# A change to a kernel

A Trainium2 kernel in raw Bass. Each change is traced through the code before it is run; then its result is given, and at the end why.

## The inputs

From the reference program:

~~~python
D_MODEL = 1024
BATCH = 1
SEQ = 512
DEPTH = 1
DEC_BATCH = 1
DEC_SEQ = 64
PAST_LEN = 256
CHUNK = 64
QBLOCK = 128
HEAD_DIM = 64
A_HEADS = 8
A_KV_HEADS = 2
IDX_HEADS = 8
IDX_DIM = 64
B_HEADS = 4
TOPK_MAX = 256
D_FF = -(-8 * D_MODEL // (3 * 256)) * 256
ROPE_THETA = 10000.0
EPS = 1e-6
A_WIDTH = A_HEADS * HEAD_DIM
A_KV_WIDTH = A_KV_HEADS * HEAD_DIM
IDX_Q_WIDTH = IDX_HEADS * IDX_DIM
B_QK_WIDTH = B_HEADS * 2 * HEAD_DIM
B_V_WIDTH = B_HEADS * 2 * HEAD_DIM
IN_SPLITS = (A_WIDTH, A_KV_WIDTH, A_KV_WIDTH, IDX_Q_WIDTH, IDX_DIM, IDX_HEADS,
             B_QK_WIDTH, B_QK_WIDTH, B_V_WIDTH, D_MODEL, D_MODEL)
IN_COLS = sum(IN_SPLITS)
SPLIT_POINTS = tuple(sum(IN_SPLITS[:i + 1]) for i in range(len(IN_SPLITS) - 1))
IDX_SCALE = (IDX_HEADS * IDX_DIM) ** -0.5
ATTN_SCALE = HEAD_DIM ** -0.5
kernel_name = 'hybrid_dsa_diff_stream_encoder_step'
_drawn_inputs = setup_inputs
def setup_inputs(seed: int = 0) -> dict:
    key = jax.random.key(seed)
    ks = jax.random.split(key, 32)
    D = D_MODEL
    def nrm(k, shape, scale):
        return jax.random.normal(k, shape, jnp.float32) * scale
    return {
        'x_prompt': nrm(ks[0], (BATCH, SEQ, D), 1.0),
        'x_sample': nrm(ks[1], (DEC_BATCH, DEC_SEQ, D), 1.0),
        'cache_a_k': nrm(ks[2], (DEPTH, DEC_BATCH, PAST_LEN, A_KV_HEADS, HEAD_DIM), 1.0),
        'cache_a_v': nrm(ks[3], (DEPTH, DEC_BATCH, PAST_LEN, A_KV_HEADS, HEAD_DIM), 1.0),
        'cache_idx_k': nrm(ks[4], (DEPTH, DEC_BATCH, PAST_LEN, IDX_DIM), 1.0),
        'cache_b_k': nrm(ks[5], (DEPTH, DEC_BATCH, PAST_LEN, B_HEADS, 2, HEAD_DIM), 1.0),
        'cache_b_v': nrm(ks[6], (DEPTH, DEC_BATCH, PAST_LEN, B_HEADS, 2 * HEAD_DIM), 1.0),
        'c_prompt': nrm(ks[7], (BATCH, D), 1.0),
        'c_sample': nrm(ks[8], (DEC_BATCH, D), 1.0),
        'w_ada': nrm(ks[9], (DEPTH, D, 6 * D), 0.5 * D ** -0.5),
        'b_ada': nrm(ks[10], (DEPTH, 6 * D), 0.02),
        'g_pre_mix': 1.0 + nrm(ks[11], (DEPTH, D), 0.05),
        'g_post_mix': 1.0 + nrm(ks[12], (DEPTH, D), 0.05),
        'g_pre_ffn': 1.0 + nrm(ks[13], (DEPTH, D), 0.05),
        'g_post_ffn': 1.0 + nrm(ks[14], (DEPTH, D), 0.05),
        'w_in': nrm(ks[15], (DEPTH, D, IN_COLS), D ** -0.5),
        'lam_q1': nrm(ks[16], (DEPTH, HEAD_DIM), 0.1),
        'lam_k1': nrm(ks[17], (DEPTH, HEAD_DIM), 0.1),
        'lam_q2': nrm(ks[18], (DEPTH, HEAD_DIM), 0.1),
        'lam_k2': nrm(ks[19], (DEPTH, HEAD_DIM), 0.1),
        'w_o_a': nrm(ks[20], (DEPTH, A_WIDTH, D), A_WIDTH ** -0.5),
        'w_o_b': nrm(ks[21], (DEPTH, B_V_WIDTH, D), B_V_WIDTH ** -0.5),
        'w_out': nrm(ks[22], (DEPTH, D, D), D ** -0.5),
        'w_gate': nrm(ks[23], (DEPTH, D, D_FF), D ** -0.5),
        'w_up': nrm(ks[24], (DEPTH, D, D_FF), D ** -0.5),
        'w_down': nrm(ks[25], (DEPTH, D_FF, D), D_FF ** -0.5),
    }
def setup_inputs(seed=0):
    import zlib
    import numpy as np
    out = dict(_drawn_inputs(seed))
    spreads = {}
    factors = {'g_post_mix': 3.707, 'g_pre_ffn': 2.902, 'g_post_ffn': 3.882}
    for name, (base, spread) in spreads.items():
        noise = np.random.default_rng([zlib.crc32(name.encode()), seed]).standard_normal(out[name].shape)
        drawn = base * np.exp(spread * noise) if base else spread * noise
        out[name] = __import__('jax').numpy.asarray(drawn.astype(out[name].dtype))
    for name, factor in factors.items():
        out[name] = (out[name] * factor).astype(out[name].dtype)
    return out
~~~

## The kernel

This version passes the check below. Parts that the changes do not touch are left out, as marked.

~~~python
import math
from contextlib import ExitStack
import numpy as np
import concourse.bass as bass
from concourse import mybir
F32 = mybir.dt.float32
F32R = mybir.dt.float32r
ALU = mybir.AluOpType
ACT = mybir.ActivationFunctionType
AX = mybir.AxisListType
P = 128
D = 1024
KC = D // P
NS, NP_ = 64, 512
T = NS + NP_
# ... lines 16 to 43 left out
MBOFF = [sum(NKEY[:i]) for i in range(5)]
NG = 8
# ... lines 46 to 55 stand in the diff
RES_ORDER = (0, 1, 3, 2, 4, 6, 5, 7)
def plan():
    ch = [("ada", n, q) for n in range(4) for q in range(4)]
# ... lines 59 to 70 stand in the diff
C_GU = C_OUT + KC
C_DN = C_GU + 2 * FC
AT = {c: i for i, c in enumerate(CH)}
IN_RING = [i for i, c in enumerate(CH) if c[0] != "v"]
# ... lines 75 to 78 left out
KT_AT = {c: i for i, c in enumerate(KTILES)}
N_KI = ROPE_AT[("qi", 3)] + 1
def ring(c):
    return RING_AT[c] if c < C_OUT else c - KC
# ... lines 83 to 85 left out
def slot(c):
    return ring(c) % RING
def raw_slot(c):
    return (c - N_ADA0) % RAW
def split_after(c):
    r = ring(c)
    last = [IN_RING[i] if i < len(IN_RING) else i + KC for i in (r + RING - 1, r + RING)]
    return range(last[0] + 1, last[1] + 1)
def schedule():
# ... lines 95 to 107 left out
        topk(5)
    c = AT[("kb", 0)]
# ... lines 110 to 117 stand in the diff
        for i, u in enumerate(periods):
            for k in range(KC * i // n, KC * (i + 1) // n):
# ... lines 120 to 137 stand in the diff
        if u < NU:
            s += [("qk", u)]
        if 0 < u <= NU:
# ... lines 141 to 149 left out
        for part, half in ((fill[u][:cut], 0), (fill[u][cut:], 1)):
# ... lines 151 to 166 left out
def build(nc, a, o):
    with ExitStack() as ctx:
# ... lines 169 to 182 left out
        cstat, _ = sb("cstat", [P, KC * 4 + P - 4], F32R)
        cs4 = cstat[:, 0:KC * 4].rearrange("p (k f) -> p k f", f=4)
        row, _ = sb("row", [P, 512])
        ident, _ = sb("ident", [P, P])
        ones, _ = sb("ones", [P, P])
        ada, _ = sb("ada", [P, 48, 2])
# ... lines 189 to 207 left out
        t4, _ = sb("t4", [P, 4, 4])
# ... lines 209 to 229 left out
        oT, _ = sb("oT", [P, KC, T], F32, A0)
# ... lines 231 to 258 left out
        acc0, n = sb("acc0", [P, T], F32, n)
# ... lines 260 to 266 left out
        oth, n = sb("oth", [P, KC, T], F32R, n)
        assert n <= off_q0
        gate0, n = sb("gate0", [P, 2, T], F32, off_q0)
        otl, n = sb("otl", [P, KC, T], F32R, n)
        mt, n = sb("mt", [P, T], F32, n)
        gate1, n = sb("gate1", [P, 2, T], F32, n)
        gates = (gate0, gate1)
# ... lines 274 to 294 left out
        pj = [pb("pj0", [P, 2, 512]), pb("pj1", [P, 2, 512])]
        lg = pb("lg", [P, 2, 512])
        tb = pb("tb", [P, 512])
        pvb = pb("pvb", [P, 512])
        def sem(name):
            return ctx.enter_context(nc.semaphore(name))
# ... lines 301 to 310 left out
        w_hi = sem("w_hi")
        w_lo = sem("w_lo")
        w_lo_dve = sem("w_lo_dve")
        wv_lo = sem("wv_lo")
        ada_used = sem("ada_used")
        down_used = sem("down_used")
        pj_full = sem("pj_full")
        pj_act = sem("pj_act")
# ... lines 319 to 325 stand in the diff
        dve = sem("dve")
        ix_full, ix_relu, ix_acc = sem("ix_full"), sem("ix_relu"), sem("ix_acc")
        lam_dots, lam_exp = sem("lam_dots"), sem("lam_exp")
        qk_ready, mx_ready, e_ready, p_ready = sem("qk_ready"), sem("mx_ready"), sem("e_ready"), sem("p_ready")
        tr_ready, pt_ready, pt_used, o_ready = (sem("tr_ready"), sem("pt_ready"), sem("pt_used"),
                                                sem("o_ready"))
        on_rms, on_ready = sem("on_rms"), sem("on_ready")
        ot_hi, ot_lo = sem("ot_hi"), sem("ot_lo")
        m_ready, m_hi, m_lo = sem("m_ready"), sem("m_hi"), sem("m_lo")
        ysq_ready, acc_ready, acc_zero = sem("ysq_ready"), sem("acc_ready"), sem("acc_zero")
        y_ready, y_scaled, yr_ready = sem("y_ready"), sem("y_scaled"), sem("yr_ready")
        x1_dve, x1_pool, gg_ready = sem("x1_dve"), sem("x1_pool"), sem("gg_ready")
        f_hi, f_lo = sem("f_hi"), sem("f_lo")
        SCHED = schedule()
        takers = []
        tile_of = {}
        def tile(who, *names):
            for name in names:
# ... lines 344 to 350 stand in the diff
            if s[0] == "end":
# ... lines 352 to 359 stand in the diff
            if d + 1 < KC:
                tile("A", AT[("ga", d + 1)])
                if d == 0:
                    tile("D", ("otr", 3))
                tile("A", AT[("gb", d + 1)])
            tile("D", ("oa", d))
            tile("D", ("ob", d))
        T_OUT = len(takers)
        takers += ["A"] * KC
        tile_of["stat1"] = len(takers); takers.append("A")
        tile_of["stat2"] = len(takers); takers.append("A")
        T_GU = len(takers)
        takers += ["A", "D"] * FC
# ... lines 373 to 378 stand in the diff
            if n >= 2:
                who = takers[n - 2]
                pe.wait_ge(pj_act if who == "A" else pj_dve, taken(n - 2, who))
        SPANS = ((1, 0, NS), (0, NS, T))
        def two(ap):
# ... lines 384 to 394 stand in the diff
                eng.wait_ge(w_lo, lo_count(c))
        def wait_raw(eng, c):
            if c < N_ADA0:
                eng.wait_ge(raw0_in[c % RAW0], 16 * (c // RAW0 + 1))
            else:
                eng.wait_ge(raw_in[raw_slot(c)], 16 * ((c - N_ADA0) // RAW + 1))
        def raw_of(c):
            return raw0[:, c % RAW0, :] if c < N_ADA0 else raw[:, raw_slot(c), :]
        def wait_used(eng, c, turns=None, chunks=0):
# ... lines 404 to 413 left out
            elif CH[c][0] == "ada":
                eng.wait_ge(ada_used, sum(x[0] == "ada" for x in CH[:c + 1]))
                return
            elif CH[c][0] == "wo":
# ... lines 418 to 424 stand in the diff
        def wait_x1(eng, n, kc):
            if kc in RES_POOL:
                eng.wait_ge(x1_pool, n * len(RES_POOL) + RES_POOL.index(kc) + 1)
            else:
                eng.wait_ge(x1_dve, n * len(RES_DVE) + RES_DVE.index(kc) + 1)
# ... lines 430 to 437 left out
            return t[:, 0, :], t[:, 1, :]
        def rope_dst_free(eng, c):
# ... lines 440 to 446 stand in the diff
                if j >= 2:
                    eng.wait_ge(qk_ready, 5 * (j - 1))
            elif name == "ka":
                eng.wait_ge(qk_ready, 15)
            elif name == "qa":
                eng.wait_ge(qk_ready, 5 * (3 + j))
# ... lines 453 to 532 left out
        def _(act):
# ... lines 534 to 541 left out
            def hi_after(c):
                for x in split_after(c):
                    hi(x)
# ... lines 545 to 548 left out
            act.activation(cs4[:, :, 0:2], cf[:, :, :], ACT.Copy).then_inc(c_hi, 1)
            for c in range(RING):
# ... lines 551 to 562 stand in the diff
            for c in range(N_ADA0 - 2):
                if c == X_AFTER - RING + 1:
                    act.wait_ge(x_in, 32)
                    for kc in range(KC):
                        act.activation(sq0[:, kc, :], xt[:, kc, :], ACT.Square).then_inc(sq_ready, 1)
# ... lines 568 to 574 stand in the diff
            for kc in range(KC):
                act.wait_ge(hf_ready, kc + 1)
                act.activation(hh[:, kc, :], hf0[:, kc % 3, :], ACT.Copy).then_inc(h_hi, 1)
# ... lines 578 to 580 left out
                hi(c)
            act.wait_ge(lam_dots, 1)
# ... lines 583 to 589 stand in the diff
                    act.wait_ge(rope_o, r)
                act.activation(two(z[:, :]), pj_view(n), ACT.Copy).then_inc(pj_act, 1)
            def rope_split(c):
                name = CH[c]
# ... lines 594 to 596 left out
                if name in KT_AT:
# ... lines 598 to 601 left out
                    for m in range(2):
                        ins = act.activation(dst[:, 0, m, :], ro[:, r % 2, :], ACT.Copy, scale=hmask[:, m:m + 1])
                    ins.then_inc(rope_hi, 1)
                else:
# ... lines 606 to 612 stand in the diff
                   .then_inc(pj_act, 1)
            ix = 0
            sets = 0
            for s in SCHED:
                if s[0] == "end":
                    c = s[1]
                    if CH[c] in ROPE_AT:
                        rope_evac(c)
                    else:
                        gate(*CH[c])
# ... lines 623 to 635 stand in the diff
                    act.wait_ge(pj_act, taken(tile_of[("v", t)], "A"))
                    if t == 0:
# ... lines 638 to 671 left out
            for kc in (0, 1, 2, 4, 5, 6, 7, 3):
                if kc == 3:
                    gate("ga", 1)
                    hi_after(AT[("ga", 1)])
# ... lines 676 to 691 stand in the diff
            for d in range(KC):
                if d < KC - 1:
                    y_tile(T_OUT + d, d, sq1)
                    hi_after(C_OUT + d)
                else:
                    y_tile(T_OUT + d, d, sq1)
            rms(tile_of["stat1"], rms1, 1)
# ... lines 699 to 704 left out
            for kc in range(KC):
                act.wait_ge(hf_ready, KC + kc + 1)
                act.activation(hh2[:, kc, :], hf1[:, kc, :], ACT.Copy).then_inc(h_hi, 1)
            def hi_down(d, k):
                act.wait_ge(down_in[k], 16 * (d + 1))
                wait_used(act, C_DN + 2 * d + k - 2)
                act.activation(dhi[k][:, :], rawd[:, k, :], ACT.Copy).then_inc(w_hi, 1)
# ... lines 712 to 718 stand in the diff
                    if t == FC - 1:
                        hi_down(0, 0)
                    for k in range(2):
                        c = C_GU + 2 * t + k + RING
                        if c < C_DN:
                            act.wait_ge(raw_in[raw_slot(c)], i * 32 + 16 * ((c - N_ADA0) // RAW + 1))
                            wait_used(act, c - RING, i, 6)
                            act.activation(whi[:, slot(c), :], raw[:, raw_slot(c), :], ACT.Copy).then_inc(w_hi, 1)
# ... lines 727 to 742 left out
        def _(pool):
            pool.memset(cstat[:, :].bitcast(F32), 0.0).then_inc(consts, 1)
            pool.memset(ones[:, :], 1.0).then_inc(consts, 1)
            pool.memset(eps[:, :], EPS).then_inc(consts, 1)
            def lo(c):
                wait_raw(pool, c)
                pool.wait_ge(w_hi, c + 1)
                slot_free(pool, c)
                dst, h, src = wlo[:, slot(c), :], whi[:, slot(c), :], raw_of(c)
# ... lines 752 to 758 stand in the diff
            for kc in range(2, KC):
                pool.wait_ge(sq_ready, kc + 1)
                pool.wait_ge(acc_ready, kc - 1)
                pool.tensor_tensor(acc0[:, :], acc0[:, :], sq0[:, kc, :], ALU.add).then_inc(acc_ready, 1)
            pool.wait_ge(rstd_ready, 1)
            for kc in range(KC):
                pool.tensor_tensor(xt[:, kc, :], xt[:, kc, :], rstd0[:, :], ALU.mult).then_inc(xr_pool, 1)
# ... lines 766 to 777 left out
            for c in (N_ADA0 - 2, N_ADA0 - 1):
                lo_after(c)
            pool.wait_ge(trig_in, 32)
# ... lines 781 to 786 stand in the diff
                        if r >= 1:
                            pool.wait_ge(rope_o, r)
                        pool.tensor_tensor(zc[:, :], z[:, :], cos[:, :], ALU.mult).then_inc(zc_ready, 1)
                        pool.wait_ge(zs_ready, 2 * (r + 1))
                        pool.wait_ge(zc_ready, r + 1)
                        if r >= 2:
                            pool.wait_ge(rope_hi, r - 1)
                            pool.wait_ge(rope_lo, r - 1)
# ... lines 795 to 810 stand in the diff
            pool.wait_ge(ada_done, 12)
# ... lines 812 to 850 left out
            def gu_lo(i, t0, n_tiles):
                for t in range(t0, t0 + n_tiles):
                    for k in range(2):
                        c = C_GU + 2 * t + k + RING
                        if c < C_DN:
                            pool.wait_ge(raw_in[raw_slot(c)], i * 32 + 16 * ((c - N_ADA0) // RAW + 1))
                            pool.wait_ge(w_hi, i * 6 + (c + 1))
                            wait_used(pool, c - RING, i, 6)
                            pool.tensor_tensor(wlo[:, slot(c), :], raw[:, raw_slot(c), :],
                                               whi[:, slot(c), :].bitcast(F32), ALU.subtract).then_inc(w_lo, 1)
            gu_lo(0, 0, 1)
# ... lines 862 to 868 stand in the diff
                pool.wait_ge(down_in[k], 16 * (d + 1))
                pool.wait_ge(w_hi, C_DN + 2 * d + k + 1)
                wait_used(pool, C_DN + 2 * d + k - 2)
                pool.tensor_tensor(dlo[k][:, :], rawd[:, k, :], dhi[k][:, :].bitcast(F32), ALU.subtract)\
# ... lines 873 to 883 left out
        def _(v):
            chain = [0]
            def link(ins):
                chain[0] += 1
                ins.then_inc(dve, 1)
                v.wait_ge(dve, chain[0])
            v.wait_ge(consts, 3)
# ... lines 891 to 900 stand in the diff
            def lo(c):
                wait_raw(v, c)
                v.wait_ge(w_hi, c + 1)
                v.tensor_tensor(wlo[:, slot(c), :], raw_of(c), whi[:, slot(c), :].bitcast(F32), ALU.subtract)\
                 .then_inc(w_lo_dve, 1)
# ... lines 906 to 908 left out
            link(v.tensor_tensor(lamv[:, 0:2, :], lamv[:, 0:2, :], lamv[:, 2:4, :], ALU.mult))
            v.tensor_reduce(lam[:, 0:2], lamv[:, 0:2, :], AX.X, ALU.add).then_inc(lam_dots, 1)
            for c in range(N_ADA0 - 1):
                if c + RING < N_ADA0:
# ... lines 913 to 919 stand in the diff
            v.wait_ge(ada_done, 4)
            def gain_scale(n, sc):
                for w in range(2):
                    v.scalar_tensor_tensor(out=gs[:, n, :, w], in0=ada[:, sc:sc + KC, w], scalar=1.0,
                                           in1=gains[:, 2 * n, :], op0=ALU.add, op1=ALU.mult).then_inc(mod_ready, 1)
# ... lines 925 to 936 left out
            def v_lo_after(c):
                for x in split_after(c):
                    if x < C_OUT and CH[x][0] == "v":
# ... lines 940 to 945 stand in the diff
            t1 = mb[:, MBOFF[1]:MBOFF[1] + NKEY[1]]
            link(v.memset(t1, 0.0))
            link(v.memset(mb[0:64, MBOFF[1] + 64:MBOFF[1] + P], NEG))
            v.wait_ge(trig_in, 32)
            def rope(c):
                r = ROPE_AT[CH[c]]
                v.wait_ge(pj_act, taken(tile_of[c], "A"))
# ... lines 953 to 956 left out
            def rope_lo_part(c):
# ... lines 958 to 960 left out
                if name in KT_AT:
                    dst = kz_of(name)
                    for m in range(2):
                        ins = v.scalar_tensor_tensor(out=dst[:, 1, m, :], in0=ro[:, r % 2, :], scalar=hmask[:, m:m + 1],
                                                     in1=dst[:, 0, m, :].bitcast(F32), op0=ALU.mult, op1=ALU.subtract)
                    ins.then_inc(rope_lo, 1)
                else:
                    qh, ql = q_of(name)
# ... lines 969 to 975 stand in the diff
            for s in SCHED:
                if s[0] == "end":
# ... lines 978 to 987 stand in the diff
                    t = s[1]
                    v.wait_ge(pj_act, taken(tile_of[("v", t)], "A"))
                    link(v.tensor_scalar(wis[:, t, :], vt[:, 2 if t == 0 else 2 + t, VW:VWI], IDX_SCALE, None, ALU.mult))
# ... lines 991 to 1032 left out
                elif s[0] == "comb":
# ... lines 1034 to 1039 left out
                    if diff:
                        link(v.scalar_tensor_tensor(out=nlr[:, u:u + 1], in0=esum[:, u, 0:1], scalar=lam[:, 2:3],
                                                    in1=rsum[:, u, 1:2], op0=ALU.mult, op1=ALU.mult))
                        ins = v.scalar_tensor_tensor(out=e0, in0=e1_, scalar=nlr[:, u:u + 1], in1=e0, op0=ALU.mult,
# ... lines 1044 to 1051 left out
                elif s[0] == "pv":
# ... lines 1053 to 1055 left out
                    if diff:
                        if u == 0:
                            v.wait_ge(ix_full, 32)
                        link(v.tensor_scalar(ob[:, u, :], pvb[:, 0:P], rsum[:, u, 0:1], None, ALU.mult))
                        v.tensor_tensor_reduce(out=on[:, :], in0=ob[:, u, :], in1=ob[:, u, :], scale=1.0, scalar=0.0,
                                               op0=ALU.mult, op1=ALU.add, accum_out=osq[:, u:u + 1]).then_inc(o_ready, 1)
# ... lines 1062 to 1068 stand in the diff
                        ins.then_inc(o_ready, 1)
                elif s[0] == "bscale":
                    v.wait_ge(on_rms, 1)
                    link(v.reciprocal(orms[:, :], orms[:, :]))
                    link(v.tensor_scalar(orms[:, :], orms[:, :], 1.0 - LAM_INIT, None, ALU.mult))
                    for h in range(4):
                        for t in range(5):
# ... lines 1076 to 1105 stand in the diff
                    if i < len(RES_DVE):
                        kc = RES_DVE[i]
                        v.tensor_tensor(ymix[:, kc, :], ymix[:, kc, :], rstd[:, :], ALU.mult).then_inc(dve, 1)
                        chain[0] += 1
                    if i:
                        kc = RES_DVE[i - 1]
                        v.wait_ge(dve, chain[0] - (1 if i < len(RES_DVE) else 0))
                        v.tensor_tensor(x1[:, kc, :], ymix[:, kc, :], x[:, kc, :], ALU.add).then_inc(x1_dve, 1)
            v.wait_ge(pj_act, taken(tile_of["stat1"], "A"))
# ... lines 1115 to 1122 left out
            for kc in range(-2, KC):
                if (own := next(turn, None)) is not None:
                    v.tensor_tensor(xr1[:, own, :], x1[:, own, :], rstd2[:, :], ALU.mult).then_inc(xr_dve, 1)
                if kc >= 0:
                    modulated_lo(1, hf1[:, kc, :], hh2, hl2, kc)
# ... lines 1128 to 1134 stand in the diff
                    v.tensor_tensor(two(ft[:, :]), pj_view(n + 1), two(sg[:, :]), ALU.mult).then_inc(pj_dve, 1)
                    v.wait_ge(pj_dve, i * 3 + taken(n + 1, "D"))
                    v.wait_ge(f_hi, i * 3 + (t + 1))
                    at_ = bass.ds(i * 3 + t, 1)
                    v.tensor_tensor(fl[:, at_, :].rearrange("p a n -> p (a n)"), ft[:, :],
                                    fh[:, at_, :].rearrange("p a n -> p (a n)").bitcast(F32), ALU.subtract).then_inc(f_lo, 1)
# ... lines 1141 to 1143 left out
            v.wait_ge(pj_act, taken(tile_of["stat3"], "A"))
# ... lines 1145 to 1148 left out
        def _(pe):
            mm = pe.matmul
            pe.wait_ge(consts, 2)
# ... lines 1152 to 1173 stand in the diff
                    pe.wait_ge(*waits[i])
                    for h in range(2):
                        ins = mm(pj[tile % 2][:, h, 0:HALF], ones[:, :], x[:, h * HALF:(h + 1) * HALF], start=(i == 0),
                                 stop=(i == len(blocks_) - 1))
                ins.then_inc(pj_full, 1)
            def blocks(c, tile, kcs, xh, xl, first, last):
                for kc in kcs:
                    b = kc * P
                    for w, x in ((whi, xh), (whi, xl), (wlo, xh)):
                        for h in range(2):
                            ins = mm(pj[tile % 2][:, h, 0:HALF], w[:, slot(c), b:b + P], x[:, kc, h * HALF:(h + 1) * HALF],
                                     start=(kc == first and w is whi and x is xh),
                                     stop=(kc == last and w is wlo))
                return ins
            for c in range(N_ADA0):
                ada_chunk(c)
                if c == 3:
                    pe.wait_ge(misc_in, 16 * 5)
                if c % 4 == 3:
                    ada_rows(c // 4)
                if c == C_STAT0:
                    stat(tile_of["stat0"], [acc0], [(acc_ready, KC - 1)])
            def outputs(src, dst):
                tile = tile_of[("otr", dst)]
                pj_free(pe, tile)
                if dst >= 4:
                    pe.wait_ge(on_ready, src + 1)
# ... lines 1201 to 1205 left out
                ins.then_inc(pj_full, 1)
# ... lines 1207 to 1209 left out
            for s in SCHED:
                if s[0] == "part":
# ... lines 1212 to 1215 left out
                    for kc in range(k0, k1):
                        if c == N_ADA0:
                            pe.wait_ge(h_lo, kc + 1)
# ... lines 1219 to 1228 stand in the diff
                    wait_lo(pe, AT[("v", KC - 1)])
                elif s[0] == "v":
# ... lines 1231 to 1277 left out
                elif s[0] == "pv":
# ... lines 1279 to 1284 left out
                    for m in range(1 if diff else 2):
# ... lines 1286 to 1289 left out
                        for b in range(NBLK[t]):
                            ins = mm(pvb[:, at_:at_ + P], pt[:, n % 3, b * P:(b + 1) * P],
# ... lines 1292 to 1305 stand in the diff
                    tile = tile_of[(name, d)]
                    pj_free(pe, tile)
# ... lines 1308 to 1313 stand in the diff
                pj_free(pe, tile)
                for kc in range(KC):
                    if d == 0:
                        pe.wait_ge(m_lo, kc + 1)
                    ins = blocks(C_OUT + d, tile, [kc], mh, ml, 0, KC - 1)
                ins.then_inc(pj_full, 1)
            stat(tile_of["stat1"], [acc1, sq1[:, KC - 1, :]], [(acc_ready, 2 * (KC - 1)), (ysq_ready, KC)])
# ... lines 1321 to 1327 left out
                        pe.wait_ge(pj_act if who == "A" else pj_dve, i * 3 + taken(tile - 2, who))
# ... lines 1329 to 1383 left out
def kernel(**inputs):
# ... lines 1385 to 1445 left out
    kb = _np.stack([k[KT_AT[("kb", h)]] for h in range(4)], axis=1)
    res = [y[NS:].reshape(1, NP_, D), y[:NS].reshape(1, NS, D)]
    for rows, v in ((slice(NS, T), vp), (slice(0, NS), vs)):
# ... lines 1449 to 1453 left out
~~~

## The check

Each version is built for the chip and then run in the instruction-level simulator with its race detector on. The run must end, and the outputs must be finite and agree with the reference within bounds. A version can fail by a data race, a semaphore race, a deadlock, NaN or inf, wrong values, a read of memory that it has not written, or a refusal by the build. The simulator fills memory that was never written with NaN and refuses most reads of bytes that still belong to an earlier tile.

## Change 1, to the kernel above

~~~diff
--- before.py
+++ after.py
@@ -46,10 +46,10 @@
 NU = NG * 5
 RING, RAW, RAW0 = 3, 3, 7
 X_AFTER = 4
-C_STAT0 = 8
+C_STAT0 = 7
 N_ADA0 = 16
 def group_chunks(g):
-    return {0: [("kb", 1), ("qb", 1)], 1: [("kb", 2), ("qb", 2)], 2: [("kb", 3), ("qb", 3)],
+    return {0: [("qb", 1)], 1: [("kb", 2), ("qb", 2)], 2: [("kb", 3), ("qb", 3)],
             3: [("ka", 0), ("qa", 0)], 4: [("qa", 1)], 5: [("qa", 2)], 6: [("qa", 3)], 7: [("ga", 0)]}[g]
 RES_POOL = (2, 5)
 RES_DVE = (0, 1, 3, 4, 6, 7)
@@ -59,12 +59,14 @@
     ch += [("ki", 0)]
     for j in range(4):
         ch += [("v", 2 * j), ("v", 2 * j + 1), ("qi", j)]
-    ch += [("kb", 0), ("qb", 0)] + [("ada", 4, q) for q in range(4)]
+    ch += [("kb", 0), ("qb", 0), ("kb", 1)]
     for g in range(NG):
-        ch += group_chunks(g) + ([("ada", 5 + g, q) for q in range(4)] if g < 7 else [])
+        ch += group_chunks(g)
     ch += [("gb", 0)]
     for d in range(KC):
-        ch += ([("ga", d + 1), ("gb", d + 1)] if d + 1 < KC else []) + [("wo", d)]
+        for n, name in enumerate(("ga", "gb")):
+            ch += ([(name, d + 1)] if d + 1 < KC else []) + [("ada", 4 + d, 2 * n), ("ada", 4 + d, 2 * n + 1)]
+        ch += [("wo", d)]
     return ch
 CH = plan()
 C_OUT = len(CH)
@@ -110,8 +112,9 @@
     s += [("part", c, 0, KC), ("end", c), ("split", c)]
     topk(3)
     c = AT[("qb", 0)]
-    ada = [("ada", AT[("ada", 4, q)]) for q in range(4)]
-    s += [("part", c, 0, KC), ("end", c)] + ada[:2] + [("split", c)] + ada[2:] + [("adarow", 4)]
+    s += [("part", c, 0, KC), ("end", c), ("split", c)]
+    c = AT[("kb", 1)]
+    s += [("part", c, 0, KC), ("end", c), ("split", c)]
     fill = {u: [] for u in range(NU + 3)}
     def spread(c, periods):
         n = len(periods)
@@ -120,18 +123,14 @@
                 fill[u] += [("part", c, k, k + 1)] + ([("end", c)] if k == KC - 1 else [])
     for g in range(7):
         u = 5 * g
-        for i, c in enumerate(group_chunks(g)):
-            spread(AT[c], (u, u + 1, u + 2) if g > 3 else (u, u + 1) if i == 0 else (u + 2, u + 3))
-        ada = [("ada", AT[("ada", 5 + g, q)]) for q in range(4)]
-        if g < 4:
-            fill[u + 4] += ada
+        chunks = [AT[c] for c in group_chunks(g)]
+        if len(chunks) == 1:
+            spread(chunks[0], (u, u + 1, u + 2))
         else:
-            fill[u + 3] += ada[:2]
-            fill[u + 4] += ada[2:]
+            spread(chunks[0], (u, u + 1))
+            spread(chunks[1], (u + 2, u + 3))
     spread(AT[("ga", 0)], (35, 36, 37))
     spread(AT[("gb", 0)], (39, 40, 41, 42))
-    for g in range(7):
-        fill[5 * g + 5].insert(1, ("adarow", 5 + g))
     waiting = []
     for u in range(NU + 3):
         cut = (len(fill[u]) + 1) // 2
@@ -319,7 +318,7 @@
         pj_dve = sem("pj_dve")
         consts = sem("consts")
         c_silu, c_hi, c_lo = sem("c_silu"), sem("c_hi"), sem("c_lo")
-        ada_sb, ada_done = sem("ada_sb"), sem("ada_done")
+        ada_sb, ada_cols, ada_done = sem("ada_sb"), sem("ada_cols"), sem("ada_done")
         sq_ready, rstd_ready, xr_dve, xr_pool = sem("sq_ready"), sem("rstd_ready"), sem("xr_dve"), sem("xr_pool")
         hf_ready, h_hi, h_lo = sem("hf_ready"), sem("h_hi"), sem("h_lo")
         mod_ready, zs_ready, zc_ready, rope_o, rope_hi, rope_lo = sem("mod_ready"), sem("zs_ready"), sem("zc_ready"), sem("rope_o"), sem("rope_hi"), sem("rope_lo")
@@ -344,7 +343,7 @@
                 tile_of[name] = len(takers)
             takers.append(who)
         for n in range(N_ADA0 // 4):
-            if n == C_STAT0 // 4:
+            if n == (C_STAT0 + 1) // 4:
                 tile("A", "stat0")
             tile("D", ("ada", n))
         for s in SCHED:
@@ -352,8 +351,6 @@
                 tile("A", s[1])
             elif s[0] == "v":
                 tile("A", ("v", s[1]))
-            elif s[0] == "adarow":
-                tile("D", ("ada", s[1]))
             elif s[0] == "otr":
                 tile("D", ("otr", s[2]))
         for d in range(KC):
@@ -373,6 +370,8 @@
         T_DN = len(takers)
         takers += ["A"] * KC
         tile_of["stat3"] = len(takers); takers.append("A")
+        def full(n):
+            return n + 1 - sum(tile_of[("ada", k)] <= n for k in range(N_ADA0 // 4))
         def taken(n, who):
             return takers[:n + 1].count(who)
         def pj_free(pe, n):
@@ -384,11 +383,13 @@
             return ap.rearrange("p (a b) -> p a b", a=2)
         def pj_view(n):
             return pj[n % 2][:, :, 0:HALF]
+        def ada_tile(n):
+            return pj[tile_of[("ada", n)] % 2] if n < N_ADA0 // 4 else lg
         def lo_count(c):
-            return ring(c) + 1 - N_ADA0
+            return sum(x[0] not in ("ada", "v") for x in CH[:c + 1]) + max(c + 1 - C_OUT, 0)
         def wait_lo(eng, c):
-            if c < N_ADA0:
-                eng.wait_ge(w_lo_dve, c + 1)
+            if c < C_OUT and CH[c][0] == "ada":
+                eng.wait_ge(w_lo_dve, 4 * CH[c][1] + CH[c][2] + 1)
             elif c < C_OUT and CH[c][0] == "v":
                 eng.wait_ge(wv_lo, CH[c][1] + 1)
             else:
@@ -418,7 +419,7 @@
                 tile = tile_of[("ob", CH[c][1])]
             else:
                 tile = tile_of[c]
-            eng.wait_ge(pj_full, tile + 1 if turns is None else turns * chunks + (tile + 1))
+            eng.wait_ge(pj_full, full(tile) if turns is None else turns * chunks + full(tile))
         def slot_free(eng, c):
             if ring(c) >= RING:
                 wait_used(eng, ring_before(c))
@@ -440,7 +441,7 @@
             name, j = c
             if name == "kb":
                 if j < 2:
-                    eng.wait_ge(pj_full, tile_of[("v", 1)] + 1)
+                    eng.wait_ge(pj_full, full(tile_of[("v", 1)]))
                 else:
                     eng.wait_ge(qk_ready, 5 * (j - 1))
             elif name == "qb":
@@ -551,12 +552,11 @@
                 hi(c)
             def rows(n):
                 act.wait_ge(ada_used, 4 * (n + 1))
-                tile = tile_of[("ada", n)]
                 if n:
-                    act.wait_ge(pj_full, tile_of[("ada", n - 1)] + 1)
-                act.activation(row[0:4, :], pj[tile % 2][0:4, 0, :], ACT.Copy).then_inc(ada_sb, 1)
+                    act.wait_ge(ada_cols, n)
+                act.activation(row[0:4, :], ada_tile(n)[0:4, 0, :], ACT.Copy).then_inc(ada_sb, 1)
             def rms(tile, dst, n):
-                act.wait_ge(pj_full, tile + 1)
+                act.wait_ge(pj_full, full(tile))
                 act.wait_ge(consts, 3)
                 act.activation(two(dst[:, :]), pj_view(tile), ACT.Sqrt, bias=eps[:, 0:1], scale=1.0 / D)\
                    .then_inc(pj_act, 1)
@@ -568,7 +568,7 @@
                 hi_after(c)
                 if c % 4 == 3:
                     rows(c // 4)
-                if c == C_STAT0:
+                if c == C_STAT0 - 1:
                     rms(tile_of["stat0"], rms0, 0)
             rows(N_ADA0 // 4 - 1)
             ahead = [*split_after(N_ADA0 - 2), *split_after(N_ADA0 - 1)]
@@ -583,7 +583,7 @@
             act.activation(lam[:, 0:2], lam[:, 0:2], ACT.Exp).then_inc(lam_exp, 1)
             def rope_evac(c):
                 n, r = tile_of[c], ROPE_AT[CH[c]]
-                act.wait_ge(pj_full, n + 1)
+                act.wait_ge(pj_full, full(n))
                 if r == 0:
                     act.wait_ge(h_lo, KC)
                 if r >= 1:
@@ -606,7 +606,7 @@
                     act.activation(q_of(name)[0], ro[:, r % 2, PAST:KEYS], ACT.Copy).then_inc(rope_hi, 1)
             def gate(name, d):
                 n = tile_of[AT[(name, d)]]
-                act.wait_ge(pj_full, n + 1)
+                act.wait_ge(pj_full, full(n))
                 if d >= 2:
                     act.wait_ge(m_ready, d - 1)
                 act.activation(two(gates[d % 2][:, 0 if name == "ga" else 1, :]), pj_view(n), ACT.Sigmoid)\
@@ -623,13 +623,9 @@
                     hi_after(c)
                 elif s[0] == "split":
                     rope_split(s[1])
-                elif s[0] == "ada":
-                    hi_after(s[1])
-                elif s[0] == "adarow":
-                    rows(s[1])
                 elif s[0] == "v":
                     t = s[1]
-                    act.wait_ge(pj_full, tile_of[("v", t)] + 1)
+                    act.wait_ge(pj_full, full(tile_of[("v", t)]))
                     blk = 2 if t == 0 else 2 + t
                     act.activation(two(vt[:, blk, :]), pj[tile_of[("v", t)] % 2][:, :, 0:VH], ACT.Copy)\
                        .then_inc(pj_act, 1)
@@ -676,16 +672,18 @@
                     act.wait_ge(pj_dve, taken(tile_of[("otr", 3)], "D"))
                 act.activation(oth[:, kc, :], oT[:, kc, :], ACT.Copy).then_inc(ot_hi, 1)
             for d in range(KC):
-                if d + 1 < KC:
-                    for name in ("ga", "gb"):
-                        if d or name == "gb":
-                            gate(name, d + 1)
-                            hi_after(AT[(name, d + 1)])
+                for i, name in enumerate(("ga", "gb")):
+                    if d + 1 < KC and (d or i):
+                        gate(name, d + 1)
+                        hi_after(AT[(name, d + 1)])
+                    for q in (2 * i, 2 * i + 1):
+                        hi_after(AT[("ada", 4 + d, q)])
+                rows(4 + d)
                 act.wait_ge(m_ready, d + 1)
                 act.activation(mh[:, d, :], mt[:, :], ACT.Copy).then_inc(m_hi, 1)
                 hi_after(AT[("wo", d)])
             def y_tile(n, d, sq):
-                act.wait_ge(pj_full, n + 1)
+                act.wait_ge(pj_full, full(n))
                 act.activation(two(sq[:, d, :]), pj_view(n), ACT.Square).then_inc(ysq_ready, 1)
                 act.activation(two(ymix[:, d, :]), pj_view(n), ACT.Copy).then_inc(pj_act, 1)
             act.activation(scratch[:, 0:1], eps[:, 0:1], ACT.Sqrt)
@@ -712,7 +710,7 @@
             def gu(i, t0, n_tiles):
                 for t in range(t0, t0 + n_tiles):
                     n = T_GU + 2 * t
-                    act.wait_ge(pj_full, i * 6 + (n + 1))
+                    act.wait_ge(pj_full, i * 6 + full(n))
                     if t:
                         act.wait_ge(pj_dve, i * 3 + taken(n - 1, "D"))
                     act.activation(two(sg[:, :]), pj_view(n), ACT.Silu).then_inc(pj_act, 1)
@@ -752,7 +750,7 @@
                 pool.tensor_tensor(dst, src, h.bitcast(F32), ALU.subtract).then_inc(w_lo, 1)
             def lo_after(c):
                 for x in split_after(c):
-                    if x >= C_OUT or CH[x][0] != "v":
+                    if x >= C_OUT or CH[x][0] not in ("v", "ada"):
                         lo(x)
             pool.wait_ge(sq_ready, 2)
             pool.tensor_tensor(acc0[:, :], sq0[:, 0, :], sq0[:, 1, :], ALU.add).then_inc(acc_ready, 1)
@@ -781,6 +779,7 @@
             for s in SCHED:
                 if s[0] == "end":
                     c = s[1]
+                    lo_after(c)
                     if CH[c] in ROPE_AT:
                         r = ROPE_AT[CH[c]]
                         pool.wait_ge(pj_act, taken(tile_of[c], "A"))
@@ -795,16 +794,15 @@
                             if ROPES[r - 2] in KT_AT:
                                 pool.wait_ge(k_out[KT_AT[ROPES[r - 2]]], 16)
                         pool.tensor_tensor(ro[:, r % 2, PAST:KEYS], zc[:, :], zs[:, :], ALU.add).then_inc(rope_o, 1)
-                    lo_after(c)
-                elif s[0] == "ada":
-                    lo_after(s[1])
                 elif s[0] == "v" and s[1] == 1:
                     pool.wait_ge(pj_act, taken(tile_of[("v", 1)], "A"))
                     pool.dma_start(o["v_p"], vt[:, 3:7, 0:VW]).then_inc(vp_out, 16)
             for d in range(KC):
-                if d + 1 < KC:
-                    lo_after(AT[("ga", d + 1)])
-                    lo_after(AT[("gb", d + 1)])
+                for i, name in enumerate(("ga", "gb")):
+                    if d + 1 < KC:
+                        lo_after(AT[(name, d + 1)])
+                    for q in (2 * i, 2 * i + 1):
+                        lo_after(AT[("ada", 4 + d, q)])
                 pool.wait_ge(m_hi, d + 1)
                 pool.tensor_tensor(ml[:, d, :], mt[:, :], mh[:, d, :].bitcast(F32), ALU.subtract).then_inc(m_lo, 1)
                 lo_after(AT[("wo", d)])
@@ -862,7 +860,7 @@
             with pool.Fori(0, FC // 3 - 1) as i:
                 gu_lo(i, 1, 3)
             gu_lo(0, FC - 3, 3)
-            pool.wait_ge(pj_full, tile_of["stat1"] + 1)
+            pool.wait_ge(pj_full, full(tile_of["stat1"]))
             pool.memset(acc2[:, :], 0.0).then_inc(acc_zero, 1)
             pool.wait_ge(acc_zero, 2)
             def lo_down(d, k):
@@ -891,10 +889,13 @@
             v.wait_ge(c_hi, 1)
             v.tensor_tensor(cs4[:, :, 2:4], cf[:, :, :], cs4[:, :, 0:2].bitcast(F32), ALU.subtract).then_inc(c_lo, 1)
             def ada_columns(n):
-                tile = tile_of[("ada", n)]
-                v.wait_ge(pj_full, tile + 1)
-                v.tensor_copy(t4[:, :, :], pj[tile % 2][:, 1, 0:16].rearrange("p (a b) -> p a b", a=4)).then_inc(pj_dve, 1)
-                v.wait_ge(pj_dve, taken(tile, "D"))
+                v.wait_ge(ada_cols, n + 1)
+                ins = v.tensor_copy(t4[:, :, :], ada_tile(n)[:, 1, 0:16].rearrange("p (a b) -> p a b", a=4))
+                if n < N_ADA0 // 4:
+                    ins.then_inc(pj_dve, 1)
+                    v.wait_ge(pj_dve, taken(tile_of[("ada", n)], "D"))
+                else:
+                    link(ins)
                 dst = ada[:, 4 * n:4 * n + 4, :]
                 link(v.tensor_tensor(dst, t4[:, :, 0:2], t4[:, :, 2:4], ALU.add))
                 v.tensor_tensor(dst, dst, bada[:, 4 * n:4 * n + 4, :], ALU.add).then_inc(ada_done, 1)
@@ -913,7 +914,7 @@
                     lo(c + RING)
                 if c % 4 == 3:
                     ada_columns(c // 4)
-                if c == C_STAT0:
+                if c == C_STAT0 - 1:
                     v.wait_ge(pj_act, taken(tile_of["stat0"], "A"))
                     v.reciprocal(rstd0[:, :], rms0[:, :]).then_inc(rstd_ready, 1)
             ada_columns(3)
@@ -940,6 +941,10 @@
                         v_lo(CH[x][1])
             v_lo_after(N_ADA0 - 2)
             v_lo_after(N_ADA0 - 1)
+            def ada_lo_after(c):
+                for x in split_after(c):
+                    if x < C_OUT and CH[x][0] == "ada":
+                        lo(x)
             v.wait_ge(lam_exp, 1)
             link(v.tensor_tensor(lam[:, 2:3], lam[:, 0:1], lam[:, 1:2], ALU.subtract))
             link(v.tensor_scalar(lam[:, 2:3], lam[:, 2:3], -1.0, -LAM_INIT, ALU.mult, ALU.add))
@@ -969,7 +974,7 @@
                     v.tensor_tensor(ql, ro[:, r % 2, PAST:KEYS], qh.bitcast(F32), ALU.subtract).then_inc(rope_lo, 1)
             def take_out(j):
                 tile = tile_of[("otr", j)]
-                v.wait_ge(pj_full, tile + 1)
+                v.wait_ge(pj_full, full(tile))
                 v.tensor_copy(oT[:, j, NS:T], pj[tile % 2][:, 0, :])
                 v.tensor_copy(oT[:, j, 0:NS], pj[tile % 2][:, 1, 0:NS]).then_inc(pj_dve, 1)
             ix = 0
@@ -978,10 +983,9 @@
                     if CH[s[1]] in ROPE_AT:
                         rope(s[1])
                     v_lo_after(s[1])
+                    ada_lo_after(s[1])
                 elif s[0] == "split":
                     rope_lo_part(s[1])
-                elif s[0] == "adarow":
-                    ada_columns(s[1])
                 elif s[0] == "otr":
                     take_out(s[2])
                 elif s[0] == "v":
@@ -1062,7 +1066,7 @@
                         v.wait_ge(o_ready, u + 1)
                     else:
                         if u == 20:
-                            v.wait_ge(pj_full, tile_of[("otr", 7)] + 1)
+                            v.wait_ge(pj_full, full(tile_of[("otr", 7)]))
                         for m in range(2):
                             ins = v.tensor_scalar(ob[:, u - 20, m * HD:m * HD + HD], pvb[:, m * P + m * HD:m * P + m * HD + HD],
                                                   rsum[:, u, m:m + 1], None, ALU.mult)
@@ -1076,30 +1080,37 @@
                             n = 5 * h + t
                             ins = v.tensor_scalar(ob[:, n, :], ob[:, n, :], orms[:, n:n + 1], None, ALU.mult)
                         ins.then_inc(on_ready, 1)
+            for i, kc in enumerate((0, 1, 2, 4, 5, 6, 7, 3)):
+                if kc == 3:
+                    take_out(3)
+                v.wait_ge(ot_hi, i + 1)
+                v.tensor_tensor(otl[:, kc, :], oT[:, kc, :], oth[:, kc, :].bitcast(F32), ALU.subtract).then_inc(ot_lo, 1)
+            for d in range(KC):
+                for i, name in enumerate(("ga", "gb")):
+                    if d + 1 < KC:
+                        ada_lo_after(AT[(name, d + 1)])
+                    for q in (2 * i, 2 * i + 1):
+                        ada_lo_after(AT[("ada", 4 + d, q)])
+                n = tile_of[("oa", d)]
+                v.wait_ge(pj_full, full(n))
+                v.wait_ge(pj_act, taken(tile_of[AT[("gb", d)]], "A"))
+                ga, gb = gates[d % 2][:, 0, :], gates[d % 2][:, 1, :]
+                v.tensor_tensor(two(ga), pj_view(n), two(ga), ALU.mult).then_inc(pj_dve, 1)
+                v.wait_ge(pj_full, full(n + 1))
+                v.tensor_tensor(two(gb), pj_view(n + 1), two(gb), ALU.mult).then_inc(pj_dve, 1)
+                v.wait_ge(pj_dve, taken(n + 1, "D"))
+                if d:
+                    v.wait_ge(m_hi, d)
+                    v.wait_ge(m_lo, d)
+                v.tensor_tensor(mt[:, :], ga, gb, ALU.add).then_inc(m_ready, 1)
+                ada_columns(4 + d)
+                ada_lo_after(AT[("wo", d)])
             v.wait_ge(ada_done, 12)
             gain_scale(1, 4 * KC)
             for n, gt in ((0, 2), (1, 5)):
                 for w in range(2):
                     v.tensor_tensor(gg[:, n, :, w], ada[:, gt * KC:gt * KC + KC, w], gains[:, 2 * n + 1, :],
                                     ALU.mult).then_inc(gg_ready, 1)
-            for i, kc in enumerate((0, 1, 2, 4, 5, 6, 7, 3)):
-                if kc == 3:
-                    take_out(3)
-                v.wait_ge(ot_hi, i + 1)
-                v.tensor_tensor(otl[:, kc, :], oT[:, kc, :], oth[:, kc, :].bitcast(F32), ALU.subtract).then_inc(ot_lo, 1)
-            for d in range(KC):
-                n = tile_of[("oa", d)]
-                v.wait_ge(pj_full, n + 1)
-                v.wait_ge(pj_act, taken(tile_of[AT[("gb", d)]], "A"))
-                ga, gb = gates[d % 2][:, 0, :], gates[d % 2][:, 1, :]
-                v.tensor_tensor(two(ga), pj_view(n), two(ga), ALU.mult).then_inc(pj_dve, 1)
-                v.wait_ge(pj_full, n + 2)
-                v.tensor_tensor(two(gb), pj_view(n + 1), two(gb), ALU.mult).then_inc(pj_dve, 1)
-                v.wait_ge(pj_dve, taken(n + 1, "D"))
-                if d:
-                    v.wait_ge(m_hi, d)
-                    v.wait_ge(m_lo, d)
-                v.tensor_tensor(mt[:, :], ga, gb, ALU.add).then_inc(m_ready, 1)
             def residual(n, rstd, x):
                 v.wait_ge(y_scaled, (n + 1) * KC)
                 for i in range(len(RES_DVE) + 1):
@@ -1128,7 +1139,7 @@
             def ffn(i, t0, n_tiles):
                 for t in range(t0, t0 + n_tiles):
                     n = T_GU + 2 * t
-                    v.wait_ge(pj_full, i * 6 + (n + 2))
+                    v.wait_ge(pj_full, i * 6 + full(n + 1))
                     v.wait_ge(pj_act, i * 3 + taken(n, "A"))
                     if t:
                         v.wait_ge(f_lo, i * 3 + t)
@@ -1152,22 +1163,24 @@
             pe.wait_ge(c_lo, 1)
             def ada_chunk(c):
                 _, n, q = CH[c]
-                tile = tile_of[("ada", n)]
                 wait_lo(pe, c)
-                if q == 0:
-                    pj_free(pe, tile)
+                if q == 0 and n < N_ADA0 // 4:
+                    pj_free(pe, tile_of[("ada", n)])
+                elif q == 0 and n == N_ADA0 // 4:
+                    pe.wait_ge(e_ready, NU)
+                elif q == 0:
+                    pe.wait_ge(ada_done, n)
                 for k in range(2):
                     kc = 2 * q + k
                     for w, part in ((whi, 0), (wlo, 1)):
-                        ins = mm(pj[tile % 2][:, 0, :], cstat[:, 4 * kc:4 * kc + P], w[:, slot(c), k * 512:(k + 1) * 512],
+                        ins = mm(ada_tile(n)[:, 0, :], cstat[:, 4 * kc:4 * kc + P], w[:, slot(c), k * 512:(k + 1) * 512],
                                  start=(kc == 0 and part == 0), stop=(kc == KC - 1 and part == 1))
                 ins.then_inc(ada_used, 1)
             def ada_rows(n):
-                tile = tile_of[("ada", n)]
                 pe.wait_ge(ada_sb, n + 1)
                 for k in range(4):
-                    ins = pe.transpose(pj[tile % 2][:, 1, 4 * k:4 * k + 4], row[0:4, k * P:(k + 1) * P], ident[0:4, 0:4])
-                ins.then_inc(pj_full, 1)
+                    ins = pe.transpose(ada_tile(n)[:, 1, 4 * k:4 * k + 4], row[0:4, k * P:(k + 1) * P], ident[0:4, 0:4])
+                ins.then_inc(ada_cols, 1)
             def stat(tile, blocks_, waits):
                 pj_free(pe, tile)
                 for i, x in enumerate(blocks_):
@@ -1219,10 +1232,6 @@
                         ins = blocks(c, tile_of[c], [kc], hh, hl, 0, KC - 1)
                         if kc == KC - 1:
                             ins.then_inc(pj_full, 1)
-                elif s[0] == "ada":
-                    ada_chunk(s[1])
-                elif s[0] == "adarow":
-                    ada_rows(s[1])
                 elif s[0] == "otr":
                     outputs(s[1], s[2])
                 elif s[0] == "vload":
@@ -1292,14 +1301,16 @@
                                      vt[:, VBLK[t] + b, col:col + P], start=(b == 0), stop=(b == NBLK[t] - 1))
                         ins.then_inc(pt_used, 1)
             for d in range(KC):
-                if d + 1 < KC:
-                    for name in ("ga", "gb"):
+                for i, name in enumerate(("ga", "gb")):
+                    if d + 1 < KC:
                         c = AT[(name, d + 1)]
                         wait_lo(pe, c)
                         pj_free(pe, tile_of[c])
                         blocks(c, tile_of[c], range(KC), hh, hl, 0, KC - 1).then_inc(pj_full, 1)
                         if d == 0 and name == "ga":
                             outputs(3, 3)
+                    for q in (2 * i, 2 * i + 1):
+                        ada_chunk(AT[("ada", 4 + d, q)])
                 c = AT[("wo", d)]
                 wait_lo(pe, c)
                 for i, name in enumerate(("oa", "ob")):
@@ -1308,6 +1319,8 @@
                     if d == 0:
                         pe.wait_ge(ot_lo, KC)
                     blocks(c, tile, range(4 * i, 4 * i + 4), oth, otl, 4 * i, 4 * i + 3).then_inc(pj_full, 1)
+                    if i == 0:
+                        ada_rows(4 + d)
             for d in range(KC):
                 tile = T_OUT + d
                 wait_lo(pe, C_OUT + d)
~~~

### Trace

1. Hunks in order.
- `C_STAT0` goes from 8 to 7. Group 0 loses `("kb", 1)`.
- `plan()`: `("kb", 1)` moves early, and ada groups 4 to 11 move into the gate loop, four chunks per `d`.
- `schedule()`: the ada fills and `adarow` entries go, and a kb1 part/end/split is added.
- New semaphore `ada_cols`.
- Tile list: the `stat0` test becomes `(C_STAT0 + 1) // 4`, and the ada tiles of groups 4 and up go.
- New `full(n)` and `ada_tile(n)` (`pj` for groups 0 to 3, then `lg`). `lo_count` and `wait_lo` are recounted.
- `pj_full` thresholds become `full(...)` everywhere.
- ACT: `rows` waits on `ada_cols`, `rms` moves to `c == C_STAT0 - 1`, and the gate loop gains ada splits and `rows(4 + d)`.
- Pool: `lo` skips ada chunks, and `lo_after(c)` comes before the rope work.
- DVE: `ada_columns` waits on `ada_cols`, the stat0 reciprocal moves to `C_STAT0 - 1`, `ada_lo_after` is new, and the gate loop moves ahead of the gains.
- PE: `ada_chunk` targets `ada_tile`, `ada_rows` increments `ada_cols`, and the gate loop issues ada chunks and rows.

2. Tile numbers at the start. For n = 0..3 the test is `n == (7 + 1) // 4`, that is 2. So ada0 = 0, ada1 = 1, stat0 = 2, ada2 = 3, ada3 = 4. `full(2)` = 3 - 2 = 1, since ada0 and ada1 have tiles at or below 2. PE's `ada_rows` now ends in `ins.then_inc(ada_cols, 1)`, and `ada_chunk` increments only `ada_used`. The first `pj_full` increment of the program is therefore the one in `stat`. The count agrees with the threshold.

3. Where does PE issue `stat`? The unchanged loop reads `ada_chunk(c)`, then `if c % 4 == 3: ada_rows(c // 4)`, then `if c == C_STAT0: stat(...)`. By hand:
- c = 3: chunk 3, then `ada_rows(0)`, which waits `ada_sb >= 1`.
- c = 4, 5, 6: chunks only.
- c = 7: chunk 7, then `ada_rows(1)`, whose first line is `pe.wait_ge(ada_sb, n + 1)`, that is `ada_sb >= 2`. After it comes `stat`, because C_STAT0 is 7.

So `stat` stands behind `ada_sb >= 2` in PE's own stream. With the old value 8, `stat` followed chunk 8, so `ada_rows(1)` also preceded it.

4. Who brings `ada_sb` to 2? Only ACT's `rows`, by `.then_inc(ada_sb, 1)`. ACT's loop `for c in range(N_ADA0 - 2)` runs `hi_after(c)`, then `if c % 4 == 3: rows(c // 4)`, then `if c == C_STAT0 - 1: rms(...)`. By hand:
- c = 2: the squares, since `X_AFTER - RING + 1` is 2.
- c = 3: `rows(0)`, `ada_sb` = 1.
- c = 4, 5: splits of chunks 7 and 8.
- c = 6: the split of chunk 9, then `rms(tile_of["stat0"], rms0, 0)`, whose first line is `act.wait_ge(pj_full, full(tile))`, that is `pj_full >= 1`.
- c = 7: `rows(1)`, which would set `ada_sb` = 2.

Does anything let ACT pass c = 6 first? By step 2 only `stat` can raise `pj_full` to 1. By step 3 `stat` is issued only after `ada_sb >= 2`. By this step that value comes only after the `rms` wait. ACT waits on PE and PE waits on ACT: a closed cycle. The old code had `rms` at c = 8, after `rows(1)` at c = 7, and was open.

5. Could a queue reorder and break the cycle? The Trainium skill's architecture page says that each engine has its own instruction stream and program counter and that engines synchronize only through semaphores. Its PSUM page calls ScalarE's queue strict FIFO, so ACT's `rows(1)` cannot pass its own earlier wait. PE's reorder window pulls only weight loads ahead, and its matmuls start in program order. The cycle holds on every schedule.

6. Do the engines actually reach these waits, or stop earlier? ACT's split of chunk 9 at c = 6 needs `ada_used >= 7`, which PE reaches with chunk 6. PE's chunks 4 to 7 need DVE's `lo` for chunks up to 7, and DVE does `lo(7)` at c = 4. DVE's `ada_columns(0)` at c = 3 waits `ada_cols >= 1`, which `ada_rows(0)` supplies. Chunk 4 needs `pj_free` of tile 1, and n < 2 gives no wait. `stat` itself would need `pj_dve >= 1` and the `acc_ready` counts, neither of which is reached. DVE at c = 6 stops on `pj_act` for stat0, also behind the blocked `rms`. All three engines come to rest here, and Pool follows at `pool.wait_ge(rstd_ready, 1)`.

7. Remaining places, briefly. Accumulation in `lg`: group 4 waits `e_ready, NU`. How much one unit raises `e_ready` stands in lines left out, though PE has by then issued the last unit's pv. Groups n > 4 wait `ada_done >= n`, which `ada_columns(n - 1)` supplies after ACT's row read and DVE's copy, so both banks of `lg` are free when `start` hits.

8. The `row` buffer: `act.wait_ge(ada_cols, n)` means that the transposes of group n - 1 have finished, so the overwrite is ordered.

9. Ring order in the gate loop for d = 0: PE uses ga1, a(4,0), a(4,1), gb1, a(4,2), a(4,3), wo0, matching `plan()`. With RING = 3, `hi_after` yields gb1, a(4,2), a(4,3), wo0, ga2, a(5,0), a(5,1), in chunk order. DVE takes the ada ones and Pool the others. For the last trip, d = 7, only ada(11, 0..3) and wo7 remain, and the `d + 1 < KC` guards agree on all engines. `ada_rows(4 + d)` stands between `oa` and `ob` on PE, and ACT's `rows(4 + d)` precedes its `m_ready` wait, so no cycle arises there.

10. `lo_count` for a late chunk counts every non-ada, non-v entry plus the output chunks, which is what Pool increments under the new filter. `w_lo_dve` counts 4n + q + 1, in DVE's order. DVE's `lo` has no slot wait of its own. It relies on `w_hi`, and the full body of ACT's `hi` stands in lines left out.

11. Pool's `lo_after(c)` before the rope work needs ACT's `hi_after(c)`, after `rope_evac(c)`, which waits `rope_o >= r` from Pool's previous trip. That closes without a cycle.

12. Weighing. The later rearrangement traces soundly, but it is never reached. The ordering fault at stat0 is certain and comes first: ACT at c = 6 waits for `pj_full >= 1`, while PE at c = 7 waits for `ada_sb >= 2`, which ACT gives only at c = 7. The forecast is a run that stops with ACT, PE, DVE and Pool waiting on each other, before any output is written.

Verdict before the run: it deadlocks (chance of passing: 3 in 100).

### Result

The version deadlocked.

~~~text
DeadlockException: Deadlock detected!
simulate(): machine quiescent with 22 timeline(s) still parked — deadlock:
  core 0 I-1780: parked on SemWait { wait: SyncWait { sync_type: semaphore, id: 150, ant_name: Some("rstd_ready"), wait_mode: sem_ge_imm, wait_value: Some(1), wait_reg: None }, receive_overhead_ns: 35 }
  core 0 I-183: parked on SemWait { wait: SyncWait { sync_type: semaphore, id: 134, ant_name: Some("w_lo"), wait_mode: sem_ge_imm, wait_value: Some(1), wait_reg: None }, receive_overhead_ns: 0 }
  core 0 I-2529: parked on SemWait { wait: SyncWait { sync_type: semaphore, id: 140, ant_name: Some("pj_act"), wait_mode: sem_ge_imm, wait_value: Some(1), wait_reg: None }, receive_overhead_ns: 7 }
[cut]
~~~

## Trying a fix

Step 4 found it: `rstd_ready` >= 1 is Pool's parked wait and `pj_act` >= 1 DVE's, both behind ACT's early `rms`. The log is cut. PE's `stat` must precede `ada_rows(1)`; testing `C_STAT0 - 1` there too keeps the earlier statistic.

~~~diff
--- before.py
+++ after.py
@@ -1205,5 +1205,5 @@
                 if c % 4 == 3:
                     ada_rows(c // 4)
-                if c == C_STAT0:
+                if c == C_STAT0 - 1:
                     stat(tile_of["stat0"], [acc0], [(acc_ready, KC - 1)])
             def outputs(src, dst):
~~~

At c = 6 PE issues `stat` after chunk 6; its needs, `pj_dve` >= 1 and `acc_ready` >= 7, come from DVE's c = 3 and from squares at ACT's c = 2. ACT then passes `rms` and reaches `rows(1)`. Tile 2 uses `pj0` while group 1 accumulates in `pj1`. The main risk is a fault hidden until now: the reuse of `lg` behind `e_ready`, or raw-slot release counts in left-out lines. A pass is likelier than not. Chance of passing: 77 in 100.

The patched version passed the check.

The pass confirms that nothing the deadlock hid fails the check; the patched version was not run on a chip. The patch cures the fault. "PE's `stat` must precede `ada_rows(1)`" is too strong: ACT's `rms` placed after `rows(1)` would also open the cycle. It also orders PE's chunk 7 after Pool's sum, which `stat` now awaits first. `e_ready` and raw-slot releases were only guessed at as risks.

## Why change 1 failed

The rule comes from the code: each engine obeys its own waits in program order, and the change closed a circle of them. Before the change, one test, `c == C_STAT0` at 8, placed the statistic on all three engines, so ACT had already run `rows(1)`. The same waits would hang a chip (not run); the hang skill page lists unsatisfiable semaphore waits as a cause.

The trace in hindsight. Steps 2 to 4 decided it, and their numbers hold when recounted, as do the splits of chunks 7, 8 and 9 and `ada_used >= 7`. One clause of step 6 misleads: `neither of which is reached` holds only of the two waits, at which PE never arrives. The counts themselves are met, since DVE's `ada_columns(0)` at c = 3 raises `pj_dve` to 1, and Pool raises `acc_ready` to 7 before its `rstd_ready` wait. The patched version's pass settles in the simulator the doubts of steps 7 and 10, since those lines are unchanged there; for the chip they stay open. Step 7 rested on left-out lines for `e_ready`, and step 10 on ACT's left-out `hi`. The trace named no second fault, and the run showed none.

To carry over. When a change moves a wait earlier in one engine's program order, or an increment later, list the increments that feed the wait and check that the engine supplying them does not first wait, in its own program order, directly or through other engines, for something the waiting engine does later.
